# A change to a kernel

A Trainium2 kernel in Tile. Each change is traced through the code before it is run; then its result is given, and at the end why.

## The inputs

From the reference program:

~~~python
D_MODEL = 1024
BATCH = 1
SEQ = 2048
DEPTH = 1
A_HEADS = 8
A_HEAD_DIM = 64
A_WIDTH = A_HEADS * A_HEAD_DIM
DECAY_LORA = 64
ICLR_LORA = 64
DECAY_SCALE = 0.6065306597
GN_EPS = 64e-5
B_HEADS = 8
QK_NOPE_DIM = 64
QK_ROPE_DIM = 32
V_HEAD_DIM = 64
Q_LORA_RANK = 256
KV_LORA_RANK = 128
B_WIDTH = B_HEADS * V_HEAD_DIM
ROPE_THETA = 10000.0
Q_BLOCK = 128
NORM_EPS = 1e-6
N_BRANCHES = 2
SHIFT_COLS = 3 * A_WIDTH + DECAY_LORA + ICLR_LORA
IN_COLS = SHIFT_COLS + A_WIDTH + Q_LORA_RANK + KV_LORA_RANK + QK_ROPE_DIM + B_WIDTH + N_BRANCHES * D_MODEL
kernel_name = 'hybrid_rwkv7_mla_gated_block'
_drawn_inputs = setup_inputs
def setup_inputs(seed: int = 0) -> dict:
    key = jax.random.key(seed)
    ks = jax.random.split(key, 24)
    n = lambda i, shape, s=1.0: s * jax.random.normal(ks[i], shape, jnp.float32)
    x = n(0, (BATCH, SEQ, D_MODEL))
    positions = (jnp.arange(SEQ, dtype=jnp.int32)[None, :]
                 + jax.random.randint(ks[1], (BATCH, 1), 0, 1024, dtype=jnp.int32))
    return {
        'x': x,
        'positions': positions,
        'g_pre': 1.0 + n(2, (D_MODEL,), 0.05),
        'w_in': n(3, (D_MODEL, IN_COLS), D_MODEL ** -0.5),
        'b_gate': n(4, (N_BRANCHES * D_MODEL,), 0.01),
        'mu_shift': jax.random.uniform(ks[5], (SHIFT_COLS,), jnp.float32),
        'w0': n(6, (A_WIDTH,), 0.5),
        'w_decay_up': n(7, (DECAY_LORA, A_WIDTH), 0.1),
        'a0': n(8, (A_WIDTH,), 0.5),
        'w_iclr_up': n(9, (ICLR_LORA, A_WIDTH), 0.5 * ICLR_LORA ** -0.5),
        'k_k': 0.85 + n(10, (A_WIDTH,), 0.05),
        'k_a': 1.0 + n(11, (A_WIDTH,), 0.05),
        'r_k': n(12, (A_HEADS, A_HEAD_DIM), 0.1),
        'gn_gain': 1.0 + n(13, (A_WIDTH,), 0.05),
        'gn_bias': n(14, (A_WIDTH,), 0.01),
        'w_out_a': n(15, (A_WIDTH, D_MODEL), A_WIDTH ** -0.5),
        'g_q': 1.0 + n(16, (Q_LORA_RANK,), 0.05),
        'w_uq': n(17, (Q_LORA_RANK, B_HEADS * (QK_NOPE_DIM + QK_ROPE_DIM)), Q_LORA_RANK ** -0.5),
        'g_kv': 1.0 + n(18, (KV_LORA_RANK,), 0.05),
        'w_ukv': n(19, (KV_LORA_RANK, B_HEADS * (QK_NOPE_DIM + V_HEAD_DIM)), KV_LORA_RANK ** -0.5),
        'w_out_b': n(20, (B_WIDTH, D_MODEL), B_WIDTH ** -0.5),
        'w_o': n(21, (D_MODEL, D_MODEL), D_MODEL ** -0.5),
        'g_post': 1.0 + n(22, (D_MODEL,), 0.05),
    }
def setup_inputs(seed=0):
    import zlib
    import numpy as np
    out = dict(_drawn_inputs(seed))
    spreads = {}
    factors = {'b_gate': 8.0,
     'k_k': 48.352,
     'gn_bias': 64.0,
     'g_q': 8.0,
     'g_kv': 8.0,
     'w0': 3.061,
     'w_decay_up': 6.136,
     'w_iclr_up': 2.937,
     'k_a': 8.0,
     'r_k': 2.729,
     'gn_gain': 8.0}
    for name, (base, spread) in spreads.items():
        noise = np.random.default_rng([zlib.crc32(name.encode()), seed]).standard_normal(out[name].shape)
        drawn = base * np.exp(spread * noise) if base else spread * noise
        out[name] = __import__('jax').numpy.asarray(drawn.astype(out[name].dtype))
    for name, factor in factors.items():
        out[name] = (out[name] * factor).astype(out[name].dtype)
    return out
~~~

## The kernel

This version passes the check below. Parts that the changes do not touch are left out, as marked.

~~~python
import math
from contextlib import ExitStack
import concourse.bass as bass
import concourse.tile as tile
from concourse import mybir
from concourse.masks import make_identity
from concourse._compat import with_exitstack
F32 = mybir.dt.float32
F32R = mybir.dt.float32r
I32 = mybir.dt.int32
BF16 = mybir.dt.bfloat16
AF = mybir.ActivationFunctionType
ALU = mybir.AluOpType
AX = mybir.AxisListType
PSUM = bass.MemoryType.PSUM
DRAM = bass.MemoryType.DRAM
P = 128
D = 1024
KC = D // P
HD = 64
NP = 4
DS = 0.6065306597
GN_EPS = 64e-5
EPS = 1e-6
C_FEAT, C_ZA, C_CQ, C_CKV, C_KPE, C_ZB, C_G = 0, 1664, 2176, 2432, 2560, 2592, 3104
INV_FREQ = [1.0, 0.5623413324356079, 0.3162277638912201, 0.17782793939113617, 0.10000000149011612,
# ... lines 27 to 29 left out
TWO_PI = 2.0 * math.pi
MAGIC = 12582912.0
def f32r(ap):
    return ap.bitcast(F32R)
def f32(ap):
    return ap.bitcast(F32)
def seq(ap, n):
    return ap.rearrange("(r p) -> r p", p=n)
@with_exitstack
def hybrid_layer(ctx, tc, x, positions, g_pre, w_in, b_gate, mu_shift, w0, w_decay_up, a0, w_iclr_up, k_k, k_a,
                 r_k, gn_gain, gn_bias, w_out_a, g_q, w_uq, g_kv, w_ukv, w_out_b, w_o, g_post, out, dbg=None):
    nc = tc.nc
    V, A, G, PE = nc.vector, nc.scalar, nc.gpsimd, nc.tensor
    T = x.shape[0]
    NS = T // 512
    NT = T // P
    dbg = dbg or {}
    cp = ctx.enter_context(tc.tile_pool(name="cp", bufs=1))
    dr = ctx.enter_context(tc.tile_pool(name="dr", bufs=1, space=DRAM))
    init = ExitStack()
    ip = init.enter_context(tc.tile_pool(name="ip", bufs=1, side="right"))
    ident = cp.tile([P, P], F32, name="ident")
    make_identity(nc, ident)
    def const(name, shape, val, dt=F32):
        t = cp.tile(shape, dt, name=name)
        G.memset(f32(t) if dt == F32R else t, val)
        return t
    mask = const("mask", [P, P], 1.0)
    for r in range(2):
        G.affine_select(out=mask[r * HD:(r + 1) * HD, 0:HD], in_=mask[r * HD:(r + 1) * HD, 0:HD],
                        pattern=[[1, HD]], compare_op=ALU.is_gt, fill=0.0, base=0, channel_multiplier=-1)
        G.affine_select(out=mask[r * HD:(r + 1) * HD, HD:P], in_=mask[r * HD:(r + 1) * HD, HD:P],
                        pattern=[[1, HD]], compare_op=ALU.is_ge, fill=0.0, base=0, channel_multiplier=-1)
    nmask = const("nmask", [P, P], 0.0)
    G.affine_select(out=nmask, in_=nmask, pattern=[[-1, P]], compare_op=ALU.is_ge, fill=-1e30, base=0,
                    channel_multiplier=1)
    nmaskT = const("nmaskT", [P, P], 0.0)
    G.affine_select(out=nmaskT, in_=nmaskT, pattern=[[1, P]], compare_op=ALU.is_ge, fill=-1e30, base=0,
                    channel_multiplier=-1)
# ... lines 69 to 82 left out
    selr = cp.tile([P, NP + 2, P], F32R, name="selr")
    selw = ip.tile([P, P], F32, name="selw")
# ... lines 85 to 99 left out
        G.affine_select(out=nbias, in_=nbias, pattern=[[0, 1]], compare_op=ALU.not_equal, fill=EPS, base=-r,
                        channel_multiplier=1)
# ... lines 102 to 104 left out
        G.affine_select(out=losgn[32 * r:32 * r + 32], in_=losgn[32 * r:32 * r + 32], pattern=[[0, 1]],
                        compare_op=ALU.is_ge, fill=0.0, base=-16, channel_multiplier=1)
    rows = ip.tile([68, P], F32, name="rows")
# ... lines 108 to 115 left out
    NR = r0
    prm = cp.tile([P, NR], F32, name="prm")
    dv = cp.tile([P, 13 + 4 + 4 + 4 + 4 + 16], F32, name="dv")
    rstd_all = cp.tile([P, NT], F32, name="rstd_all")
    with tc.tile_pool(name="ps0", bufs=1, space=PSUM) as ps0:
        pp = ps0.tile([P, 512], F32, name="pp")
        PE.transpose(pp[:, :NR], rows[:NR, :], ident[:NR, :NR])
        A.copy(prm, pp[:, :NR])
    init.close()
    def col(name, i=0):
        return prm[:, at[name] + i:at[name] + i + 1]
    def cols(name, n):
        return prm[:, at[name]:at[name] + n]
    OMU, HW0, HA0, HKA, OKA, HBG = 0, 13, 17, 21, 25, 29
# ... lines 130 to 134 left out
    G.tensor_scalar(dv[:, HBG:HBG + 16], cols("bg", 16), 0.5, None, op0=ALU.mult)
    def dcol(o, i=0):
        return dv[:, o + i:o + i + 1]
    def dtile(name, shape, dt=F32):
        return dr.tile(shape, dt, name=name)
# ... lines 140 to 147 left out
    d_q = [dtile(f"d_q{i}", [2, HD, 32, 32]) for i in range(2)]
    d_lat = {(i, s): dtile(f"d_lat{i}_{s}", [P, 512]) for i in range(3) for s in range(NS)}
    d_rn = {s: dtile(f"d_rn{s}", [P, 512], F32R) for s in range(NS)}
    with tc.tile_pool(name="rp", bufs=1) as rp, tc.tile_pool(name="rps", bufs=1, space=PSUM) as rps:
        W = [P, NT, 16]
        posi = rp.tile([P, NT], I32, name="posi")
        nc.sync.dma_start(posi, positions.rearrange("(t p) -> p t", p=P), allow_slow_non_contiguous=True)
        posf = rp.tile([P, NT], F32, name="posf")
        V.tensor_copy(posf, posi)
        ifr = rp.tile([P, 16], F32, name="ifr")
        for i, v in enumerate(INV_FREQ):
            G.memset(ifr[:, i:i + 1], v)
        ang = rp.tile(W, F32, name="ang")
        V.tensor_tensor(ang, posf.unsqueeze(2).to_broadcast(W), ifr.unsqueeze(1).to_broadcast(W), op=ALU.mult)
        parts = []
        rest = ang
        for k, step in enumerate((65536.0, 64.0)):
            pt = rp.tile(W, F32, name=f"part{k}")
            m = MAGIC * step
            V.tensor_scalar(pt, rest, m, m, op0=ALU.add, op1=ALU.subtract)
            nr = rp.tile(W, F32, name=f"rest{k}")
# ... lines 169 to 172 left out
        frac = rp.tile(W, F32, name="frac")
        V.memset(frac, 0.0)
        tmp = rp.tile(W, F32, name="tmpa")
        tmp2 = rp.tile(W, F32, name="tmpb")
        def reduce_turns(t):
            V.tensor_scalar(tmp2, t, MAGIC, MAGIC, op0=ALU.add, op1=ALU.subtract)
            V.tensor_tensor(t, t, tmp2, op=ALU.subtract)
# ... lines 180 to 193 left out
        hpart = rp.tile(W, F32, name="hpart")
        V.tensor_scalar(hpart, rest, MAGIC / 1024.0, MAGIC / 1024.0, op0=ALU.add, op1=ALU.subtract)
        V.tensor_tensor(rest, rest, hpart, op=ALU.subtract)
# ... lines 197 to 203 left out
        V.tensor_scalar(tmp, rest, float(inv2pi), None, op0=ALU.mult)
        V.tensor_tensor(frac, frac, tmp, op=ALU.add)
        reduce_turns(frac)
        cs = rp.tile([P, NT, P], F32, name="cs")
        lim = math.pi * (1 - 2e-7)
        sin_t = rp.tile(W, F32, name="sin_t")
        cos_t = rp.tile(W, F32, name="cos_t")
        V.tensor_scalar(tmp, frac, TWO_PI, lim, op0=ALU.mult, op1=ALU.min)
        V.tensor_scalar(tmp, tmp, -lim, None, op0=ALU.max)
        A.activation(sin_t, tmp, AF.Sin)
        V.tensor_scalar(frac, frac, 0.25, None, op0=ALU.add)
        reduce_turns(frac)
        V.tensor_scalar(tmp, frac, TWO_PI, lim, op0=ALU.mult, op1=ALU.min)
# ... lines 217 to 223 left out
        for s in range(NS):
            pr = rps.tile([P, 512], F32, name="pr", tag="pr", bufs=2)
            for i in range(4):
                PE.transpose(pr[:, i * P:(i + 1) * P], cs[:, s * 4 + i, :], ident)
            rt = rp.tile([P, 512], F32, name="rt", tag="rt", bufs=2)
            A.copy(rt, pr)
            nc.sync.dma_start(d_rope[:, s * 512:(s + 1) * 512], rt)
    def load_xT(pool, psp, ptag, s, first):
        XH = [pool.tile([P, 4, 512], F32R, name=f"xh{k}", tag=f"xh{k}", bufs=1) for k in range(2)]
        XL = [pool.tile([P, 4, 512], F32R, name=f"xl{k}", tag=f"xl{k}", bufs=1) for k in range(2)]
        for i in range(4):
            tt = s * 4 + i
            xt = pool.tile([P, D], F32, name="xt", tag="xt", bufs=2)
            nc.sync.dma_start(xt, x[tt * P:(tt + 1) * P, :])
            if first:
                junk = pool.tile([P, D], BF16, name="xjunk", tag="xjunk", bufs=1)
                ss = pool.tile([P, 1], F32, name="xss", tag="xss", bufs=2)
# ... lines 241 to 244 left out
            for k in range(2):
                pt = psp.tile([P, 512], F32, name="xps", tag=ptag, bufs=2)
# ... lines 247 to 252 left out
        return XH, XL
    def split(hi, lo, src, ehi, elo):
        (ehi.copy if ehi is A else ehi.tensor_copy)(hi, src)
        elo.tensor_tensor(lo, src, f32(hi), op=ALU.subtract)
    def load_w(pool, src, nk, n, elo=None, bufs=3, tag="w", pieces=None):
        res = []
        for k0 in range(0, nk, 4):
            m = min(4, nk - k0)
            raw = pool.tile([P, m, P], F32, name=f"{tag}raw", tag=f"{tag}raw", bufs=2)
# ... lines 262 to 264 left out
            wh = pool.tile([P, m, P], F32R, name=f"{tag}h", tag=f"{tag}h", bufs=bufs)
            wl = pool.tile([P, m, P], F32R, name=f"{tag}l", tag=f"{tag}l", bufs=bufs)
            split(wh[:, :, 0:n], wl[:, :, 0:n], raw[:, :, 0:n], A, elo or G)
            res += [(wh[:, c, 0:n], wl[:, c, 0:n]) for c in range(m)]
        return res
    def mm3(ps, pairs):
        n = len(pairs)
        for i, ((lh, ll), (rh, rl)) in enumerate(pairs):
            PE.matmul(ps, lhsT=lh, rhs=rh, start=(i == 0), stop=False)
            PE.matmul(ps, lhsT=lh, rhs=rl, start=False, stop=False)
            PE.matmul(ps, lhsT=ll, rhs=rh, start=False, stop=(i == n - 1))
    def proj(ps, w, X):
        XH, XL = X
        mm3(ps, [(w[c], (XH[c // 4][:, c % 4, :], XL[c // 4][:, c % 4, :])) for c in range(KC)])
    g_rep = cp.tile([P, D], F32, name="g_rep")
    nc.sync.dma_start(g_rep, g_pre.rearrange("(o n) -> o n", o=1).to_broadcast([P, D]))
    with ExitStack() as st:
        sb = st.enter_context(tc.tile_pool(name="p1", bufs=1))
        pp = st.enter_context(tc.tile_pool(name="p1s", bufs=1, space=PSUM))
        lora = []
        for nm, wsrc, base in (("wd", w_decay_up, 0), ("wa", w_iclr_up, 64)):
            raw = sb.tile([P, 512], F32, name="lraw", tag="fsh", bufs=2)
            for r in range(2):
                nc.sync.dma_start(raw[r * HD:(r + 1) * HD, :], wsrc)
            w1 = sb.tile([P, 512], F32R, name=f"{nm}1", bufs=1)
            w2 = sb.tile([P, 512], F32R, name=f"{nm}2", bufs=1)
# ... lines 291 to 295 left out
        halo = sb.tile([P, 13], F32, name="halo")
        G.memset(halo, 0.0)
        Xinv = sb.tile([P, 16, HD], F32, name="Xinv")
        G.memset(Xinv, 0.0)
        def shift(ps, j):
            mf = sb.tile([P, 512], F32, name="mf", tag="mf", bufs=2)
            A.mul(mf, ps, col("mu", j))
            f = sb.tile([P, 512], F32, name="fsh", tag="fsh", bufs=2)
            V.scalar_tensor_tensor(f[:, 1:512], ps[:, 1:512], dcol(OMU, j), mf[:, 0:511], op0=ALU.mult, op1=ALU.add)
            V.scalar_tensor_tensor(f[:, 0:1], ps[:, 0:1], dcol(OMU, j), halo[:, j:j + 1], op0=ALU.mult, op1=ALU.add)
            G.tensor_copy(halo[:, j:j + 1], mf[:, 511:512])
            return f
        def wtile(c0, n=P):
            return load_w(sb, w_in[:, c0:c0 + n], KC, n)
        def pj():
            return pp.tile([P, 512], F32, name="pj", tag="pj", bufs=2)
        def proj_seg(s):
            X = load_xT(sb, pp, "pj", s, True)
            cols_ = slice(s * 512, (s + 1) * 512)
            ps = pj()
            proj(ps, wtile(1536), X)
            f = shift(ps, 12)
            A.activation(f[0:HD, :], f[0:HD, :], AF.Tanh)
            nc.sync.dma_start(d_wa[s], f)
            n2 = pp.tile([P, 512], F32, name="n2", tag="n2", bufs=1)
            for p in range(NP):
                ps = pj()
                proj(ps, wtile(512 + p * P), X)
                f = shift(ps, 4 + p)
                nc.sync.dma_start(d_f["k", p, s], f)
                sq = sb.tile([P, 512], F32, name="sq", tag="sq", bufs=2)
                A.activation(sq, f, AF.Square, scale=col("kk", p))
                PE.matmul(n2[32 * p:32 * p + 32, :], lhsT=s_hd, rhs=sq, start=True, stop=(p >= 2),
                          skip_group_check=True)
            for i, (c0, w) in enumerate(((C_CQ, 0), (C_CQ + P, 0), (C_CKV, 1))):
                ps = pj()
                proj(ps, wtile(c0), X)
                f = sb.tile([P, 512], F32, name="lat", tag="fsh", bufs=2)
                A.copy(f, ps)
                nc.sync.dma_start(d_lat[i, s], f)
                sq = sb.tile([P, 512], F32, name="sq", tag="sq", bufs=2)
                A.activation(sq, ps, AF.Square)
                PE.matmul(n2[32 * w:32 * w + 32, :], lhsT=(s_cq, s_kv)[w], rhs=sq, start=False, stop=(i >= 1),
                          skip_group_check=True)
            nr = sb.tile([P, 512], F32, name="nr", tag="sq", bufs=2)
            V.tensor_scalar(nr, n2, nbias[:, 0:1], 1e-24, op0=ALU.add, op1=ALU.max)
            A.activation(nr, nr, AF.Sqrt)
            V.reciprocal(nr, nr)
            nh = sb.tile([P, 512], F32R, name="nh", tag="mf", bufs=2)
            A.copy(nh, nr)
            R = sb.tile([P, 512], F32R, name="R", tag="R", bufs=1)
            V.scalar_tensor_tensor(R, f32(nh), losgn[:, 0:1], nr, op0=ALU.mult, op1=ALU.add)
# ... lines 348 to 352 left out
            rt = sb.tile([P, 512], F32, name="rtab", tag="mf", bufs=2)
            nc.sync.dma_start(rt[0:HD], d_rope[0:HD, cols_])
            ra = sb.tile([P, 512], F32, name="ra", tag="sq", bufs=2)
            rb = sb.tile([P, 512], F32, name="rb", tag="sq", bufs=2)
            V.tensor_tensor(ra[0:32], ps[0:32, :], rt[0:32, :], op=ALU.mult)
            V.tensor_tensor(rb[0:32], ps[32:64, :], rt[32:64, :], op=ALU.mult)
            kr = sb.tile([P, 2, 512], F32R, name="krt", tag="lhl", bufs=1)
# ... lines 360 to 362 left out
            for i in range(3):
                f = sb.tile([P, 512], F32, name="lat2", tag="fsh", bufs=2)
                nc.sync.dma_start(f, d_lat[i, s])
                bc = pj()
                PE.matmul(bc, lhsT=selr[:, NP + (i == 2), :], rhs=R, start=True, stop=True)
                g = col("gq", i) if i < 2 else col("gkv")
                V.scalar_tensor_tensor(f, f, g, bc, op0=ALU.mult, op1=ALU.mult)
                lhl = sb.tile([P, 2, 512], F32R, name="lhl", tag="lhl", bufs=1)
                split(lhl[:, 0, :], lhl[:, 1, :], f, A, G)
                G.dma_start(d_cq[s][:, i, :, :] if i < 2 else d_kv[s], lhl)
            for p in range(NP):
                for nm, c0, j in (("r", 0, 0), ("v", 1024, 8)):
                    ps = pj()
                    proj(ps, wtile(c0 + p * P), X)
                    f = shift(ps, j + p)
                    nc.sync.dma_start(d_f[nm, p, s], f)
        def uv_new():
            return sb.tile([P, 2, NP, HD], F32, name="uv", tag="uv", bufs=5)
        def elem(hs, uv0):
            s, o = hs // 2, (hs % 2) * 256
            cs_ = slice(o, o + 256)
            wat = sb.tile([P, 256], F32, name="wat", tag="wat", bufs=1)
            nc.sync.dma_start(wat, d_wa[s][:, cs_])
            Rn = sb.tile([P, 256], F32R, name="Rn", tag="Rn", bufs=1)
            G.dma_start(Rn, d_rn[s][:, cs_])
            hl = [sb.tile([P, 256], F32R, name=f"hl{k}", tag=f"hl{k}", bufs=1) for k in range(2)]
            for k in range(2):
                a_, b_ = slice(k * HD, (k + 1) * HD), slice((1 - k) * HD, (2 - k) * HD)
                G.tensor_copy(hl[k][a_, :], wat[a_, :])
                V.tensor_tensor(hl[k][b_, :], wat[a_, :], f32(hl[k][a_, :]), op=ALU.subtract)
            E = {"AR": [], "BT": [], "bvb": [], "BK": []}
            pcs = sb.tile([P, 4, NP], F32, name="pcs", tag="pcs", bufs=2)
            vts = []
            for p in range(NP):
                def t_(name, bufs=1, shape=(P, 256)):
                    return sb.tile(list(shape), F32, name=name, tag=name, bufs=bufs)
                kf, rf, vf = t_("kf", 2), t_("rf", 2), t_("vf", 5)
                for n_, f_ in (("k", kf), ("r", rf), ("v", vf)):
                    nc.sync.dma_start(f_, d_f[n_, p, s][:, cs_])
                vts.append(vf)
                wa = pp.tile([P, 2, 256], F32, name="wa", tag="z", bufs=2)
                for k in range(2):
                    w1, w2 = lora[k]
                    PE.matmul(wa[:, k, :], lhsT=w1[:, p * P:(p + 1) * P], rhs=hl[k], start=True, stop=False)
                    PE.matmul(wa[:, k, :], lhsT=w2[:, p * P:(p + 1) * P], rhs=hl[k], start=False, stop=True)
                th, ta = t_("th"), t_("ta")
                A.activation(th, wa[:, 0, :], AF.Tanh, scale=0.5, bias=dcol(HW0, p))
# ... lines 410 to 413 left out
                Pt = sb.tile([P, 4, HD + 1], F32, name="Pt", tag="Pt", bufs=1)
# ... lines 415 to 423 left out
                rn = pp.tile([P, 512], F32, name="rn", tag="z", bufs=2)
# ... lines 425 to 427 left out
                AR = sb.tile([P, 4, P], F32, name="AR", tag="AR", bufs=8)
# ... lines 429 to 433 left out
                BK = sb.tile([P, 4, P], F32, name="BK", tag="BK", bufs=4)
                lo, hi = slice(0, HD), slice(HD, P)
                V.tensor_tensor(BK[lo, :, 0:HD], v4(kk)[lo], v4(Pi)[lo], op=ALU.mult)
                V.tensor_tensor(BK[hi, :, 0:HD], v4(u)[hi], v4(Pi)[hi], op=ALU.mult)
                G.tensor_tensor(BK[lo, :, HD:P], v4(u)[lo], v4(Pi)[lo], op=ALU.mult)
                G.tensor_tensor(BK[hi, :, HD:P], v4(kk)[hi], v4(Pi)[hi], op=ALU.mult)
                V.scalar_tensor_tensor(rf, rf, col("rk", p), u, op0=ALU.mult, op1=ALU.mult)
                bo = pp.tile([P, 512], F32, name="bo", tag="z", bufs=2)
                PE.matmul(bo[:, 0:256], lhsT=blk1, rhs=rf, start=True, stop=True)
                bv = sb.tile([P, 256], F32, name="bv", tag="bv", bufs=6)
                V.tensor_tensor(bv, bo[:, 0:256], vf, op=ALU.mult)
                G.tensor_scalar(bv, bv, col("gb", p), None, op0=ALU.add)
                bs = sb.tile([P, 4, P], F32, name="bs", tag="bs", bufs=1)
                G.tensor_tensor(bs, BK, Pt[:, :, HD:HD + 1].to_broadcast([P, 4, P]), op=ALU.mult)
                pb = pp.tile([P, 512], F32, name="pb", tag="z", bufs=2)
                for c in range(4):
                    PE.transpose(pb[:, c * P:(c + 1) * P], bs[:, c, :], ident)
                BT = sb.tile([P, 4, P], F32, name="BT", tag="BT", bufs=4)
                A.copy(BT.rearrange("p c t -> p (c t)"), pb)
                E["AR"].append(AR)
                E["BK"].append(BK)
                E["BT"].append(BT)
                E["bvb"].append(bv)
            uvs = []
            for c in range(4):
                uvs.append(uv_new() if c else uv0)
            for i in range(2):
                pv = pp.tile([P, NP, P], F32, name="pv", tag="z", bufs=2)
                for p in range(NP):
                    PE.transpose(pv[:, p, :], vts[p][:, i * P:(i + 1) * P], ident)
                for c2 in range(2):
                    for h in range(2):
                        dst = uvs[2 * i + c2][(1 - h) * HD:(2 - h) * HD, h, :, :]
                        src = pv[c2 * HD:(c2 + 1) * HD, :, h * HD:(h + 1) * HD]
                        if h == 0:
                            A.copy(dst, src)
                        else:
                            V.tensor_copy(dst, src)
            E["uv"] = uvs
            E["pcs"] = pcs
            return E
        def zinv(hs, E):
            Zm = sb.tile([P, 2, 16, P], F32, name="Zm", tag="Zm", bufs=1)
            mb = mask.unsqueeze(1).to_broadcast([P, 4, P])
            for p in range(NP):
                for h in range(2):
                    b = slice(h * HD, (h + 1) * HD)
                    pz = pp.tile([P, 4, P], F32, name="pz", tag="z", bufs=2)
                    for c in range(4):
                        PE.matmul(pz[:, c, :], lhsT=E["BK"][p][b, c, :], rhs=E["AR"][p][b, c, :], start=True, stop=True)
                    V.tensor_tensor(Zm[:, h, 4 * p:4 * p + 4, :], pz, mb, op=ALU.mult)
            Qg = sb.tile([HD, 32, 32], F32, name="Qg", tag="Qg", bufs=1)
            dq = d_q[hs % 2]
            for j in range(2):
                for h in range(2):
                    r = slice(h * HD + 32 * j, h * HD + 32 * j + 32)
                    q = slice(j * 32 + h * 16, j * 32 + h * 16 + 16)
                    nc.sync.dma_start(dq[0, q].rearrange("u r n -> r u n"), Zm[r, h, :, 32 * j:32 * j + 32])
            nc.sync.dma_start(Qg, dq[0])
            tq = sb.tile([HD, 256], F32, name="tq", tag="tq", bufs=1)
            for s_ in range(1, 31):
                n = 31 - s_
                t3 = tq[:, 0:s_ * n].rearrange("p (r n) -> p r n", r=s_)
                V.tensor_tensor(t3, Qg[:, 0:s_, s_:s_ + 1].to_broadcast([HD, s_, n]),
                                Qg[:, s_:s_ + 1, s_ + 1:32].to_broadcast([HD, s_, n]), op=ALU.mult)
                V.tensor_tensor(Qg[:, 0:s_, s_ + 1:32], Qg[:, 0:s_, s_ + 1:32], t3, op=ALU.add)
            G.memset(Qg.rearrange("p r n -> p (r n)")[:, 0:1024:33], 1.0)
            X = Xinv
            nc.sync.dma_start(dq[1], Qg)
            for h in range(2):
                for j in range(2):
                    r = slice(h * HD + 32 * j, h * HD + 32 * j + 32)
                    q = slice(j * 32 + h * 16, j * 32 + h * 16 + 16)
                    nc.sync.dma_start(X[r, :, 32 * j:32 * j + 32], dq[1, q].rearrange("u r n -> r u n"))
            XT = sb.tile([P, 16, 32], F32, name="XT", tag="XT", bufs=1)
            for h in range(2):
                V.transpose(XT[h * HD:h * HD + 32], X[h * HD:h * HD + 32, :, 0:32])
            pf = pp.tile([P, 16, 32], F32, name="pf", tag="z", bufs=2)
            for u in range(16):
                for h in range(2):
                    b = h * HD
                    PE.matmul(pf[b + 32:b + 64, u, :], lhsT=Zm[b:b + 32, h, u, 32:64], rhs=XT[b:b + 32, u, :],
                              start=True, stop=True)
            FT = sb.tile([P, 16, 32], F32, name="FT", tag="FT", bufs=1)
            for h in range(2):
                A.copy(FT[h * HD + 32:h * HD + 64], pf[h * HD + 32:h * HD + 64])
            px = pp.tile([P, 16, 32], F32, name="px", tag="z", bufs=2)
            for u in range(16):
                for h in range(2):
                    b = h * HD
                    PE.matmul(px[b:b + 32, u, :], lhsT=FT[b + 32:b + 64, u, :], rhs=X[b + 32:b + 64, u, 32:64],
                              start=True, stop=True)
            for h in range(2):
                A.copy(X[h * HD:h * HD + 32, :, 32:64], px[h * HD:h * HD + 32])
            for p in range(NP):
                for h in range(2):
                    b = slice(h * HD, (h + 1) * HD)
                    G.tensor_copy(Zm[b, h, 4 * p:4 * p + 4, 0:HD], E["AR"][p][b, :, 0:HD])
            E["Zm"], E["X"] = Zm, X
        def chain(hs, E, nxt):
            Zm, X, uvs, pcs = E["Zm"], E["X"], E["uv"], E["pcs"]
            s, o = hs // 2, (hs % 2) * 256
            Y = [pp.tile([P, 2, NP, HD], F32, name=f"Y{h}", tag=f"Y{h}", bufs=1) for h in range(2)]
            for c in range(4):
                uv = uvs[c]
                i, t0 = c // 2, (c % 2) * HD
                ch = pp.tile([P, 2, NP, HD], F32, name="ch", tag="ch", bufs=1)
                for p in range(NP):
                    for h in range(2):
                        PE.matmul(ch[h * HD:(h + 1) * HD, 0, p, :], lhsT=Zm[:, h, 4 * p + c, 0:HD], rhs=uv[:, h, p, :],
                                  start=True, stop=True)
                rs = sb.tile([P, NP, HD], F32, name="rs", tag="rs", bufs=2)
# ... lines 546 to 551 left out
                sp = sb.tile([P, NP, HD], F32, name="sp", tag="sp", bufs=2)
# ... lines 553 to 561 left out
                for p in range(NP):
                    for h in range(2):
                        b = slice(h * HD, (h + 1) * HD)
                        PE.matmul(ch[b, 0, p, :], lhsT=E["BT"][p][:, c, b], rhs=uv[:, h, p, :], start=True, stop=True)
                nu = uvs[c + 1] if c < 3 else nxt
                if nu is not None:
                    for h in range(2):
                        b = slice(h * HD, (h + 1) * HD)
                        V.tensor_tensor(nu[b, h], ch[b, 0], sp[b], op=ALU.add)
                for h in range(2):
                    for p in range(NP):
                        PE.matmul(Y[h][t0:t0 + HD, i, p, :], lhsT=Zm[:, h, 4 * p + c, HD:P], rhs=uv[:, h, p, :],
                                  start=False, stop=(p == NP - 1 and c >= 2), skip_group_check=True)
            ys = []
            for i in range(2):
                y = sb.tile([P, NP, 2, HD], F32, name="y", tag="y", bufs=2)
                for h in range(2):
                    A.copy(y[:, :, h, :], Y[h][:, i])
                ys.append(y)
            pts = [pp.tile([P, 2, 2, P], F32, name="ypt", tag=f"Y{k}", bufs=1) for k in range(2)]
            for i in range(2):
                y = ys[i]
                yf = y.rearrange("p q h d -> p (q h) d")
                m16 = sb.tile([P, 8], F32, name="m16", tag="m16", bufs=2)
# ... lines 586 to 588 left out
                y2 = sb.tile([P, 8, HD], F32, name="y2", tag="y2", bufs=1)
                A.activation(y2, yf, AF.Square)
                v16 = sb.tile([P, 8], F32, name="v16", tag="v16", bufs=2)
                V.tensor_reduce(v16, y2, axis=AX.X, op=ALU.add)
                G.tensor_scalar(v16, v16, 1.0 / HD, GN_EPS, op0=ALU.mult, op1=ALU.add)
                G.tensor_tensor(v16, v16, mhalf[:, 0:8], op=ALU.pow)
                V.tensor_tensor(yf, yf, v16.unsqueeze(2).to_broadcast([P, 8, HD]), op=ALU.mult)
                for p in range(NP):
                    PE.transpose(pts[p // 2][:, p % 2, i, :], y[:, p].rearrange("p h d -> p (h d)"), ident)
            for p in range(NP):
                yo = sb.tile([P, 256], F32, name="yo", tag="yo", bufs=2)
                V.scalar_tensor_tensor(yo, pts[p // 2][:, p % 2].rearrange("p i t -> p (i t)"), col("gg", p),
                                       E["bvb"][p], op0=ALU.mult, op1=ALU.add)
                nc.sync.dma_start(d_ya[p, s][:, o:o + 256], yo)
        prev = None
        for s in range(NS):
            proj_seg(s)
            for hs in (2 * s, 2 * s + 1):
                uv0 = uv_new()
                if prev is not None:
                    chain(*prev, uv0)
                else:
                    for h in range(2):
                        G.memset(uv0[h * HD:(h + 1) * HD, h], 0.0)
                E = elem(hs, uv0)
                zinv(hs, E)
                prev = (hs, E)
        chain(*prev, None)
    if "stop1" in dbg:
        return
    scale = 1.0 / math.sqrt(96.0)
    with ExitStack() as st:
        sb = st.enter_context(tc.tile_pool(name="p2", bufs=1))
        pp = st.enter_context(tc.tile_pool(name="p2s", bufs=1, space=PSUM))
        kvl = sb.tile([P, 2, T], F32R, name="kvl")
        for s in range(NS):
            G.dma_start(kvl[:, :, s * 512:(s + 1) * 512], d_kv[s])
        rtab = sb.tile([P, T], F32, name="rtab2")
        nc.sync.dma_start(rtab[HD:P, :], d_rope[HD:P, :])
        KH = [sb.tile([P, T], F32R, name=f"KH{i}") for i in range(4)]
        KL = [sb.tile([P, T], F32R, name=f"KL{i}") for i in range(4)]
        k98 = sb.tile([P, 1], F32, name="k98")
        G.memset(k98, 0.0)
        G.memset(k98[96:128], 1.0)
        G.affine_select(out=k98, in_=k98, pattern=[[0, 1]], compare_op=ALU.is_ge, fill=0.0, base=97,
                        channel_multiplier=-1)
# ... lines 635 to 639 left out
        QH = [sb.tile([P, 512], F32R, name=f"QH{i}") for i in range(4)]
        QL = [sb.tile([P, 512], F32R, name=f"QL{i}") for i in range(4)]
        M4 = [sb.tile([P, 4, 32], F32, name=f"M4{i}") for i in range(2)]
# ... lines 643 to 646 left out
        osel = sb.tile([P, NS, HD], F32, name="osel")
# ... lines 648 to 651 left out
        bsel = sb.tile([P, NS, P], F32, name="bsel")
# ... lines 653 to 658 left out
        Vt = sb.tile([P, NT, 512], F32, name="Vt")
        wv3 = w_ukv.rearrange("k (h n) -> k h n", n=P)
        vraw = sb.tile([P, 8, HD], F32, name="vraw", tag="pt", bufs=6)
        nc.sync.dma_start(vraw, wv3[:, :, HD:P])
        vh = sb.tile([P, 512], F32R, name="vh", tag="pt", bufs=6)
        vl = sb.tile([P, 512], F32R, name="vl", tag="pt", bufs=6)
        split(vh, vl, vraw.rearrange("p h n -> p (h n)"), G, G)
        for t in range(NT):
            ps = pp.tile([P, 512], F32, name="pv2", tag="st", bufs=2)
# ... lines 668 to 671 left out
        for p in range(NP):
            kb0 = (p % 2) * 2
            kraw = sb.tile([P, 2, HD], F32, name="kraw", tag="kraw", bufs=2)
            nc.sync.dma_start(kraw, wv3[:, 2 * p:2 * p + 2, 0:HD])
            kwh = sb.tile([P, P], F32R, name="kwh", tag="kwh", bufs=2)
            kwl = sb.tile([P, P], F32R, name="kwl", tag="kwl", bufs=2)
            split(kwh, kwl, kraw.rearrange("p h n -> p (h n)"), G, G)
            for s in range(NS):
                ps = pp.tile([P, 512], F32, name="pk", tag="m1", bufs=1)
# ... lines 681 to 692 left out
            psum_s = pp.tile([P, 512], F32, name="psum_s", tag="sum", bufs=1)
            Ou = sb.tile([P, NS, 512], F32, name="Ou", tag="Ou", bufs=1)
            for g in range(NS):
                cqt = sb.tile([P, 2, 2, 512], F32R, name="cqt", tag="cqt", bufs=1)
# ... lines 697 to 700 left out
                for h in range(2):
                    q_h, q_l = QH[qi0 + h], QL[qi0 + h]
                    kh, kl = KH[kb0 + h], KL[kb0 + h]
                    ps = pp.tile([P, 512], F32, name="pq", tag="m1", bufs=1)
# ... lines 705 to 707 left out
                    ra = sb.tile([P, 512], F32, name="qra", tag="qra", bufs=1)
                    rb = sb.tile([P, 512], F32, name="qrb", tag="qrb", bufs=1)
# ... lines 710 to 713 left out
                    mx = sb.tile([P, 4, NS], F32, name="mx", tag="mx", bufs=2)
                    for j in range(4):
                        for c in range(g + 1):
                            w = 512 if c < g else (j + 1) * P
                            pm = pp.tile([P, 512], F32, name="pm", tag="mx", bufs=3)
# ... lines 719 to 723 left out
                    m1 = sb.tile([P, 4], F32, name="m1", tag="m1", bufs=2)
                    V.tensor_reduce(m1, mx[:, :, 0:g + 1], axis=AX.X, op=ALU.max)
                    mh = sb.tile([P, 4], F32R, name="mh", tag="mh", bufs=2)
# ... lines 727 to 731 left out
                    pn = pp.tile([P, 512], F32, name="pn", tag="m1", bufs=1)
# ... lines 733 to 735 left out
                po = pp.tile([P, 512], F32, name="po", tag="po", bufs=1)
                acc = [None, None]
                nk = 4 * g + 4
                for kb in range(nk):
# ... lines 740 to 742 left out
                    for h in range(2):
                        q_h, q_l = QH[qi0 + h], QL[qi0 + h]
                        kh, kl = KH[kb0 + h], KL[kb0 + h]
                        ps = pp.tile([P, 512], F32, name="pst", tag="st", bufs=2)
                        mm3(ps[:, q0:512], [((kh[:, ks_], kl[:, ks_]), (q_h[:, q0:512], q_l[:, q0:512]))])
                        if kb == 0:
                            pt = sb.tile([P, 512], F32, name="acc", tag=f"acc{h}", bufs=2)
                            acc[h] = pt
                        else:
                            pt = sb.tile([P, 512], F32, name="pt", tag="pt", bufs=6)
# ... lines 753 to 766 left out
            rec = sb.tile([P, 512], F32, name="rec", tag="rec", bufs=1)
            V.reciprocal(rec, psum_s)
            for g in range(NS):
                bc = pp.tile([P, 512], F32, name="bc2", tag="m1", bufs=1)
# ... lines 771 to 775 left out
    with ExitStack() as st:
        sb = st.enter_context(tc.tile_pool(name="p3", bufs=1))
        pp = st.enter_context(tc.tile_pool(name="p3s", bufs=1, space=PSUM))
        gp_rep = sb.tile([P, D], F32, name="gp_rep")
        nc.sync.dma_start(gp_rep, g_post.rearrange("(o n) -> o n", o=1).to_broadcast([P, D]))
        def pj():
            return pp.tile([P, 512], F32, name="pj3", tag="pj", bufs=2)
        def t_(name, bufs=2):
            return sb.tile([P, 512], F32, name=name, tag=name, bufs=bufs)
        for s in range(NS):
            X = load_xT(sb, pp, "tr", s, False)
            B = []
            for br, c0, dsrc in ((0, C_ZA, d_ya), (1, C_ZB, d_ob)):
                BH = sb.tile([P, NP, 512], F32R, name=f"BH{br}", tag=f"BH{br}", bufs=1)
                BL = sb.tile([P, NP, 512], F32R, name=f"BL{br}", tag=f"BL{br}", bufs=1)
# ... lines 791 to 801 left out
            MH = sb.tile([P, KC, 512], F32R, name="MH", tag="MH", bufs=1)
            ML = sb.tile([P, KC, 512], F32R, name="ML", tag="ML", bufs=1)
            for m in range(KC):
                prods = []
                for br, wsrc in ((0, w_out_a), (1, w_out_b)):
# ... lines 807 to 811 left out
                    po = pp.tile([P, 512], F32, name="py", tag="py", bufs=2)
                    wo = load_w(sb, wsrc[:, m * P:(m + 1) * P], NP, P)
                    BH, BL = B[br]
# ... lines 815 to 819 left out
            h2 = [sb.tile([P, D], F32, name=f"h2{i}", tag=f"h2{i}", bufs=1) for i in range(4)]
            ss = sb.tile([P, 4, 2], F32, name="ss3", tag="ss3", bufs=2)
            for n in range(2):
                ns_ = slice(n * 512, (n + 1) * 512)
                ws = []
                for c in range(KC):
                    raw = sb.tile([P, 512], F32, name="wfr", tag="wfr", bufs=2)
                    nc.sync.dma_start(raw, w_o[c * P:(c + 1) * P, ns_])
                    wh = sb.tile([P, 512], F32R, name="wfh", tag="wfh", bufs=8)
                    wl = sb.tile([P, 512], F32R, name="wfl", tag="wfl", bufs=8)
                    split(wh, wl, raw, A, V)
                    ws.append((wh, wl))
                for i in range(4):
                    po = pp.tile([P, 512], F32, name="pout", tag="py", bufs=2)
# ... lines 834 to 838 left out
            s4 = sb.tile([P, 4], F32, name="s4", tag="s4", bufs=2)
# ... lines 840 to 842 left out
            for i in range(4):
                tt = s * 4 + i
                xr = sb.tile([P, D], F32, name="xr", tag="xt", bufs=2)
# ... lines 846 to 849 left out
_INS = ['x', 'positions', 'g_pre', 'w_in', 'b_gate', 'mu_shift', 'w0', 'w_decay_up', 'a0', 'w_iclr_up', 'k_k', 'k_a',
        'r_k', 'gn_gain', 'gn_bias', 'w_out_a', 'g_q', 'w_uq', 'g_kv', 'w_ukv', 'w_out_b', 'w_o', 'g_post']
_FLAT = {'x': (2048, 1024), 'positions': (2048,), 'r_k': (512,)}
def kernel(**inputs):
# ... lines 854 to 858 left out
    for name in _INS:
# ... lines 860 to 863 left out
        args.append(nc.dram_tensor(f"in_{name}_dram", a.shape, mybir.dt.from_np(a.dtype), kind="ExternalInput").ap())
    args.append(nc.dram_tensor("out_0_dram", (2048, 1024), F32, kind="ExternalOutput").ap())
    with tile.TileContext(nc) as tc:
        hybrid_layer(tc, *args)
    r = _run(nc, [arrays], core_ids=[0])
    return r.results[0]["out_0_dram"].reshape(1, 2048, 1024)
~~~

## The check

Each version is built for the chip and then run in the instruction-level simulator with its race detector on. The run must end, and the outputs must be finite and agree with the reference within bounds. A version can fail by a data race, a semaphore race, a deadlock, NaN or inf, wrong values, a read of memory that it has not written, or a refusal by the build. The simulator fills memory that was never written with NaN and refuses most reads of bytes that still belong to an earlier tile. Tile gives a tile its slot at its first write; tiles of one tag take their slots in the order in which the code first writes them, while other ready work may be reordered; a deadlock over slots is found when the kernel is built. The race detector takes semaphore waits and drains, with what follows from them, as order. Queue order serves between TensorE's matmuls and transposes, except in the row-tile case below; on another engine it does not order a compute instruction's write after an earlier compute instruction's read, whatever the distance. It also counts as data races, when nothing orders them, two engines on one PSUM bank and 32-partition quadrant, reads included; two matmuls from different row tiles of one tiling mode into one bank and quadrant; and two Pool instructions in which different Q7 cores both read or both write the same 16 partitions, the cores being counted from each operand's start partition. A wait on an engine's compute instruction covers its earlier compute instructions. Most reads of SBUF or PSUM bytes last written under another tensor's name are refused, padding included.

## Change 1, to the kernel above

~~~diff
--- before.py
+++ after.py
@@ -33,6 +33,17 @@
     return ap.bitcast(F32R)
 def f32(ap):
     return ap.bitcast(F32)
+def weave(*streams):
+    live = []
+    for gen, n in streams:
+        live.append([0.0, 1.0 / max(n, 1), gen])
+    while live:
+        st = min(live, key=lambda t: t[0])
+        try:
+            next(st[2])
+            st[0] += st[1]
+        except StopIteration:
+            live.remove(st)
 def seq(ap, n):
     return ap.rearrange("(r p) -> r p", p=n)
 @with_exitstack
@@ -317,6 +328,7 @@
             f = shift(ps, 12)
             A.activation(f[0:HD, :], f[0:HD, :], AF.Tanh)
             nc.sync.dma_start(d_wa[s], f)
+            yield
             n2 = pp.tile([P, 512], F32, name="n2", tag="n2", bufs=1)
             for p in range(NP):
                 ps = pj()
@@ -327,6 +339,7 @@
                 A.activation(sq, f, AF.Square, scale=col("kk", p))
                 PE.matmul(n2[32 * p:32 * p + 32, :], lhsT=s_hd, rhs=sq, start=True, stop=(p >= 2),
                           skip_group_check=True)
+                yield
             for i, (c0, w) in enumerate(((C_CQ, 0), (C_CQ + P, 0), (C_CKV, 1))):
                 ps = pj()
                 proj(ps, wtile(c0), X)
@@ -337,6 +350,7 @@
                 A.activation(sq, ps, AF.Square)
                 PE.matmul(n2[32 * w:32 * w + 32, :], lhsT=(s_cq, s_kv)[w], rhs=sq, start=False, stop=(i >= 1),
                           skip_group_check=True)
+                yield
             nr = sb.tile([P, 512], F32, name="nr", tag="sq", bufs=2)
             V.tensor_scalar(nr, n2, nbias[:, 0:1], 1e-24, op0=ALU.add, op1=ALU.max)
             A.activation(nr, nr, AF.Sqrt)
@@ -360,6 +374,7 @@
             G.tensor_tensor(ra[0:32], ra[0:32], rb[0:32], op=ALU.add)
             split(kr[0:32, 0, :], kr[0:32, 1, :], ra[0:32], G, G)
             G.dma_start(d_kr[:, :, cols_], kr[0:32])
+            yield
             for i in range(3):
                 f = sb.tile([P, 512], F32, name="lat2", tag="fsh", bufs=2)
                 nc.sync.dma_start(f, d_lat[i, s])
@@ -376,9 +391,10 @@
                     proj(ps, wtile(c0 + p * P), X)
                     f = shift(ps, j + p)
                     nc.sync.dma_start(d_f[nm, p, s], f)
+                    yield
         def uv_new():
             return sb.tile([P, 2, NP, HD], F32, name="uv", tag="uv", bufs=5)
-        def elem(hs, uv0):
+        def elem(hs, E):
             s, o = hs // 2, (hs % 2) * 256
             cs_ = slice(o, o + 256)
             wat = sb.tile([P, 256], F32, name="wat", tag="wat", bufs=1)
@@ -390,16 +406,14 @@
                 a_, b_ = slice(k * HD, (k + 1) * HD), slice((1 - k) * HD, (2 - k) * HD)
                 G.tensor_copy(hl[k][a_, :], wat[a_, :])
                 V.tensor_tensor(hl[k][b_, :], wat[a_, :], f32(hl[k][a_, :]), op=ALU.subtract)
-            E = {"AR": [], "BT": [], "bvb": [], "BK": []}
-            pcs = sb.tile([P, 4, NP], F32, name="pcs", tag="pcs", bufs=2)
-            vts = []
+            pcs = E["pcs"]
             for p in range(NP):
                 def t_(name, bufs=1, shape=(P, 256)):
                     return sb.tile(list(shape), F32, name=name, tag=name, bufs=bufs)
                 kf, rf, vf = t_("kf", 2), t_("rf", 2), t_("vf", 5)
                 for n_, f_ in (("k", kf), ("r", rf), ("v", vf)):
                     nc.sync.dma_start(f_, d_f[n_, p, s][:, cs_])
-                vts.append(vf)
+                E["vf"].append(vf)
                 wa = pp.tile([P, 2, 256], F32, name="wa", tag="z", bufs=2)
                 for k in range(2):
                     w1, w2 = lora[k]
@@ -443,24 +457,46 @@
                 bv = sb.tile([P, 256], F32, name="bv", tag="bv", bufs=6)
                 V.tensor_tensor(bv, bo[:, 0:256], vf, op=ALU.mult)
                 G.tensor_scalar(bv, bv, col("gb", p), None, op0=ALU.add)
+                E["AR"].append(AR)
+                E["BK"].append(BK)
+                E["bvb"].append(bv)
+                yield
+        def zinv(hs, E, uv0):
+            Zm = sb.tile([P, 2, 16, P], F32, name="Zm", tag="Zm", bufs=1)
+            mb = mask.unsqueeze(1).to_broadcast([P, 4, P])
+            for p in range(NP):
+                for h in range(2):
+                    b = slice(h * HD, (h + 1) * HD)
+                    pz = pp.tile([P, 4, P], F32, name="pz", tag="z", bufs=2)
+                    for c in range(4):
+                        PE.matmul(pz[:, c, :], lhsT=E["BK"][p][b, c, :], rhs=E["AR"][p][b, c, :], start=True, stop=True)
+                    V.tensor_tensor(Zm[:, h, 4 * p:4 * p + 4, :], pz, mb, op=ALU.mult)
+                yield
+            Qg = sb.tile([HD, 32, 32], F32, name="Qg", tag="Qg", bufs=1)
+            dq = d_q[hs % 2]
+            for j in range(2):
+                for h in range(2):
+                    r = slice(h * HD + 32 * j, h * HD + 32 * j + 32)
+                    q = slice(j * 32 + h * 16, j * 32 + h * 16 + 16)
+                    nc.sync.dma_start(dq[0, q].rearrange("u r n -> r u n"), Zm[r, h, :, 32 * j:32 * j + 32])
+            nc.sync.dma_start(Qg, dq[0])
+            E["BT"] = []
+            for p in range(NP):
                 bs = sb.tile([P, 4, P], F32, name="bs", tag="bs", bufs=1)
-                G.tensor_tensor(bs, BK, Pt[:, :, HD:HD + 1].to_broadcast([P, 4, P]), op=ALU.mult)
+                G.tensor_tensor(bs, E["BK"][p], E["pcs"][:, :, p:p + 1].to_broadcast([P, 4, P]), op=ALU.mult)
                 pb = pp.tile([P, 512], F32, name="pb", tag="z", bufs=2)
                 for c in range(4):
                     PE.transpose(pb[:, c * P:(c + 1) * P], bs[:, c, :], ident)
                 BT = sb.tile([P, 4, P], F32, name="BT", tag="BT", bufs=4)
                 A.copy(BT.rearrange("p c t -> p (c t)"), pb)
-                E["AR"].append(AR)
-                E["BK"].append(BK)
                 E["BT"].append(BT)
-                E["bvb"].append(bv)
-            uvs = []
-            for c in range(4):
-                uvs.append(uv_new() if c else uv0)
+                if p % 2:
+                    yield
+            uvs = E["uv"] = [uv0] + [uv_new() for _ in range(3)]
             for i in range(2):
                 pv = pp.tile([P, NP, P], F32, name="pv", tag="z", bufs=2)
                 for p in range(NP):
-                    PE.transpose(pv[:, p, :], vts[p][:, i * P:(i + 1) * P], ident)
+                    PE.transpose(pv[:, p, :], E["vf"][p][:, i * P:(i + 1) * P], ident)
                 for c2 in range(2):
                     for h in range(2):
                         dst = uvs[2 * i + c2][(1 - h) * HD:(2 - h) * HD, h, :, :]
@@ -469,27 +505,6 @@
                             A.copy(dst, src)
                         else:
                             V.tensor_copy(dst, src)
-            E["uv"] = uvs
-            E["pcs"] = pcs
-            return E
-        def zinv(hs, E):
-            Zm = sb.tile([P, 2, 16, P], F32, name="Zm", tag="Zm", bufs=1)
-            mb = mask.unsqueeze(1).to_broadcast([P, 4, P])
-            for p in range(NP):
-                for h in range(2):
-                    b = slice(h * HD, (h + 1) * HD)
-                    pz = pp.tile([P, 4, P], F32, name="pz", tag="z", bufs=2)
-                    for c in range(4):
-                        PE.matmul(pz[:, c, :], lhsT=E["BK"][p][b, c, :], rhs=E["AR"][p][b, c, :], start=True, stop=True)
-                    V.tensor_tensor(Zm[:, h, 4 * p:4 * p + 4, :], pz, mb, op=ALU.mult)
-            Qg = sb.tile([HD, 32, 32], F32, name="Qg", tag="Qg", bufs=1)
-            dq = d_q[hs % 2]
-            for j in range(2):
-                for h in range(2):
-                    r = slice(h * HD + 32 * j, h * HD + 32 * j + 32)
-                    q = slice(j * 32 + h * 16, j * 32 + h * 16 + 16)
-                    nc.sync.dma_start(dq[0, q].rearrange("u r n -> r u n"), Zm[r, h, :, 32 * j:32 * j + 32])
-            nc.sync.dma_start(Qg, dq[0])
             tq = sb.tile([HD, 256], F32, name="tq", tag="tq", bufs=1)
             for s_ in range(1, 31):
                 n = 31 - s_
@@ -497,6 +512,8 @@
                 V.tensor_tensor(t3, Qg[:, 0:s_, s_:s_ + 1].to_broadcast([HD, s_, n]),
                                 Qg[:, s_:s_ + 1, s_ + 1:32].to_broadcast([HD, s_, n]), op=ALU.mult)
                 V.tensor_tensor(Qg[:, 0:s_, s_ + 1:32], Qg[:, 0:s_, s_ + 1:32], t3, op=ALU.add)
+                if s_ % 10 == 0:
+                    yield
             G.memset(Qg.rearrange("p r n -> p (r n)")[:, 0:1024:33], 1.0)
             X = Xinv
             nc.sync.dma_start(dq[1], Qg)
@@ -508,6 +525,7 @@
             XT = sb.tile([P, 16, 32], F32, name="XT", tag="XT", bufs=1)
             for h in range(2):
                 V.transpose(XT[h * HD:h * HD + 32], X[h * HD:h * HD + 32, :, 0:32])
+            yield
             pf = pp.tile([P, 16, 32], F32, name="pf", tag="z", bufs=2)
             for u in range(16):
                 for h in range(2):
@@ -530,6 +548,7 @@
                     b = slice(h * HD, (h + 1) * HD)
                     G.tensor_copy(Zm[b, h, 4 * p:4 * p + 4, 0:HD], E["AR"][p][b, :, 0:HD])
             E["Zm"], E["X"] = Zm, X
+            yield
         def chain(hs, E, nxt):
             Zm, X, uvs, pcs = E["Zm"], E["X"], E["uv"], E["pcs"]
             s, o = hs // 2, (hs % 2) * 256
@@ -572,6 +591,7 @@
                     for p in range(NP):
                         PE.matmul(Y[h][t0:t0 + HD, i, p, :], lhsT=Zm[:, h, 4 * p + c, HD:P], rhs=uv[:, h, p, :],
                                   start=False, stop=(p == NP - 1 and c >= 2), skip_group_check=True)
+                yield
             ys = []
             for i in range(2):
                 y = sb.tile([P, NP, 2, HD], F32, name="y", tag="y", bufs=2)
@@ -600,20 +620,56 @@
                 V.scalar_tensor_tensor(yo, pts[p // 2][:, p % 2].rearrange("p i t -> p (i t)"), col("gg", p),
                                        E["bvb"][p], op0=ALU.mult, op1=ALU.add)
                 nc.sync.dma_start(d_ya[p, s][:, o:o + 256], yo)
-        prev = None
-        for s in range(NS):
-            proj_seg(s)
-            for hs in (2 * s, 2 * s + 1):
-                uv0 = uv_new()
-                if prev is not None:
-                    chain(*prev, uv0)
+            yield
+        uvq = [uv_new()]
+        for h in range(2):
+            G.memset(uvq[0][h * HD:(h + 1) * HD, h], 0.0)
+        Es = {}
+        def new_E(hs):
+            Es[hs] = {"AR": [], "bvb": [], "BK": [], "vf": [],
+                      "pcs": sb.tile([P, 4, NP], F32, name="pcs", tag="pcs", bufs=2)}
+            return Es[hs]
+        def solve(hs):
+            E = Es.pop(hs)
+            yield from zinv(hs, E, uvq[0])
+            if hs + 1 < 2 * NS:
+                uvq[0] = uv_new()
+                nxt = uvq[0]
+            else:
+                nxt = None
+            yield from chain(hs, E, nxt)
+        NSOLVE = 17
+        def mixer(steps):
+            for ea, eb in steps:
+                if ea is None:
+                    yield from solve(eb)
+                elif eb is None:
+                    yield from elem(ea, new_E(ea))
                 else:
-                    for h in range(2):
-                        G.memset(uv0[h * HD:(h + 1) * HD, h], 0.0)
-                E = elem(hs, uv0)
-                zinv(hs, E)
-                prev = (hs, E)
-        chain(*prev, None)
+                    a, b = elem(ea, new_E(ea)), solve(eb)
+                    pat = "bbbbabbabbabbab"
+                    for ch in pat:
+                        if next({"a": a, "b": b}[ch], None) is not None:
+                            pass
+                        yield
+                    for g in (a, b):
+                        for _ in g:
+                            yield
+        for s in range(NS + 1):
+            if s == 0:
+                steps = []
+            elif s == 1:
+                steps = [(0, None), (1, 0)]
+            else:
+                steps = [(2 * s - 2, 2 * s - 3), (2 * s - 1, 2 * s - 2)]
+            if s == NS:
+                steps.append((None, 2 * NS - 1))
+            streams = []
+            if steps:
+                streams.append((mixer(steps), 40))
+            if s < NS:
+                streams.append((proj_seg(s), 17))
+            weave(*streams)
     if "stop1" in dbg:
         return
     scale = 1.0 / math.sqrt(96.0)
@@ -863,7 +919,7 @@
         arrays[f"in_{name}_dram"] = a
         args.append(nc.dram_tensor(f"in_{name}_dram", a.shape, mybir.dt.from_np(a.dtype), kind="ExternalInput").ap())
     args.append(nc.dram_tensor("out_0_dram", (2048, 1024), F32, kind="ExternalOutput").ap())
-    with tile.TileContext(nc) as tc:
+    with tile.TileContext(nc, schedule_with_timeline_sim=True) as tc:
         hybrid_layer(tc, *args)
     r = _run(nc, [arrays], core_ids=[0])
     return r.results[0]["out_0_dram"].reshape(1, 2048, 1024)
~~~

### Trace

1. The diff, hunk by hunk.
   - `weave` is new Python: it advances the generator with the least progress.
   - `proj_seg` gains yields: 1 + 4 + 3 + 1 + 8 = 17.
   - `elem` takes `E`, puts `vf` in it, and yields once per `p`. It no longer makes `bs`, `pb`, `BT` or `uvs`.
   - `zinv` now makes `bs` (bufs=1), `pb` (tag "z", bufs=2), `BT` (bufs=4), the uv tiles (bufs=5) and `pv` (tag "z"), and scales by `E["pcs"]` instead of `Pt`.
   - `chain` yields 4 + 1 times.
   - The driver is replaced by `new_E`, `solve`, `mixer` and the `s` loop, which runs `elem(hs+1)` inside `solve(hs)` by the pattern "bbbbabbabbabbab".
   - The tile context gets `schedule_with_timeline_sim=True`.
   - No `bufs` value changes.
   - Partly left out are hybrid_layer's own body, chain, elem, kernel, load_w, load_xT and proj_seg.

2. Does each `elem` read DRAM that has been written? At s=0 only `proj_seg(0)` runs. At s=1 the steps are (0, None) and (1, 0), both elem calls on segment 0. At s=2 they are (2, 1) and (3, 2), elem calls on segment 1. At s=4 they are (6, 5), (7, 6) and (None, 7), with no projection. Every `d_f`, `d_wa` and `d_rn` read is on segment s-1, written in full by the previous trip of the loop. Order holds through the DRAM tiles' dependencies.

3. Is the replaced operand of `bs` legal and written? `E["pcs"][:, :, p:p + 1]` is [P, 4, 1], broadcast to [P, 4, P], all in SBUF, on Pool. The lines that write `pcs` are left out, as are the ones that fill `Pt`'s last column, so equality of the two is not visible. The tile was already read by `chain` through `E["pcs"]`, and its two slots serve hs and hs+1. Nothing printed contradicts the substitution.

4. Counts for `mixer`. Generator a (`elem`) yields 4 times. Generator b yields 4 (the `pz` loop) + 2 (BT) + 3 (s_ = 10, 20, 30) + 1 (XT) + 1 (end) = 11 in `zinv`, then 5 in `chain`. The pattern has 11 b and 4 a. The traced order of code is therefore:
   - b1-b4: `pz` for p = 0..3
   - a: elem p0
   - b5, b6: BT for 0, 1 and 2, 3
   - a: elem p1
   - b7: uv, `pv`, solve to 10
   - b8: solve to 20
   - a: elem p2
   - b9, b10: solve to 30, then XT
   - a: elem p3
   - b11: `pf`, `px`
   
   After these, all of `chain(hs)` runs. The `None` test inside the loop has no effect on instructions.

5. BK has 4 slots. Elem p0 of hs+1 writes a fifth BK before the code reaches `bs` of p=0, which reads the first. Does this lock? The first `bs` needs only BK[0], `pcs` and its own slot, and no "z" tile, so it is ready work that may be scheduled ahead of the new BK. The `pz` matmuls that read BK[0] are earlier still. The new BK then gets its slot. The "z" tile `bo` of p0 depends on `rf` and `u`, not on BK. This one resolves.

6. The vf tag has 5 slots. Elem(1) p0 takes the fifth. Elem p1 needs vf[0] of hs=0, which both `pv` tiles in b7 read. Order on tag z is wa1, rn1, bo1, pv0, pv1. `bo1` is held until `V.tensor_tensor(bv, bo[:, 0:256], vf, op=ALU.mult)`, which waits for the new vf. One z slot remains, and pv0 and then pv1 pass through it, as their readers only copy into uv tiles. After pv1 vf[0] is free, so this is tight but moves.

7. uv has 5 slots: uv0 plus three for hs, and one `nxt` written in the chain. The previous four are finished by the previous chain. AR has 8 slots: four for hs and four for hs+1. Both counts fit.

8. bv has 6 slots: `bv = sb.tile([P, 256], F32, name="bv", tag="bv", bufs=6)`. Its last reader is in the tail of `chain`: `E["bvb"][p], op0=ALU.mult, op1=ALU.add`. Formerly `chain(*prev, uv0)` was traced before the next `elem`, so the readers preceded the new writers. Now take hs=0 at s=1:
   - elem(0): bv tiles 0..3.
   - elem(1) p0, p1: tiles 4, 5. All six slots are taken.
   - elem(1) p2: tile 6, which needs tile 0's slot.
   - elem(1) p3: tile 7, which needs tile 1's slot.
   
   Tile 0 is released only after `yo` of p=0 in `chain(0)`. Can that `yo` be pulled ahead of bv 6, as `bs` was in step 5?

9. Following what chain(0) needs: `yo` reads `pts`, transposes of `y`, copied from `Y`, whose matmuls read Zm and uv. `chain` unpacks `X = E["X"]`. The line that uses X lies in the left-out lines 546 to 551, between the `ch` matmuls and `sp`, the only span where the solved inverse can enter. X is finished by `A.copy(X[h * HD:h * HD + 32, :, 32:64], px[...])`. `px` multiplies FT, which copies `pf`. Both are tag "z", bufs=2.

10. Order on tag z from elem p2 on: wa2, rn2, bo2, wa3, rn3, bo3, pf, px. By hand:
    - wa2 and rn2 are taken and freed by their readers.
    - bo2 is written by the `blk1` matmul. Its only reader is the write of bv 6, which is blocked, so z slot one is held.
    - wa3 and rn3 pass through slot two.
    - bo3 takes slot two. Its reader is the write of bv 7, blocked behind bv 6 and needing tile 1.
    - pf, the next first write on z, finds both slots held.
    
    Reordering other ready work does not help, since first writes on a tag keep code order and pf comes after bo3.

11. The cycle: pf waits for a z slot; the slots wait for bv 6 and bv 7; bv 6 waits for `yo` p=0 of chain(0); that waits for X, so for px, so for pf. Should something stall elem p3 earlier, pf is still behind bo3 and the cycle stands. `proj_seg` uses only tags pj and n2 in PSUM, so its position in `weave` changes nothing. The timeline option alters priorities, not slot counts.

12. Remaining places. PSUM banks are z 2, pj 2, n2 1, ch 1, Y0 and Y1 2, which makes 8 as before. Tags sq, mf and fsh are used only by `proj_seg` in the mixed phase. `Xinv` is single, and `zinv(hs+1)` comes after all of `chain(hs)`, so its dependencies are tracked in order.

13. Weighing: steps 2 to 7 and 12 leave nothing failing in view. Steps 8 to 11 give a slot cycle in the first mixed step, solve(0) with elem(1), on every schedule, met at build time before any value or race can show. The part resting on unseen lines is only that the chain reads X. The forecast is a deadlock over slots.

Verdict before the run: it deadlocks (chance of passing: 7 in 100).

### Result

The version deadlocked.

~~~text
DeadlockException: Deadlock detected!
Tile bs_3581 (needed by I-3582, InstTensorTensor from kernel.py::486) is waiting for a slot of tag 'bs' (without tag= or offset=, a tile's tag is its name) of pool 'p1' (bufs=1); all of that tag's slots are held by bs_3572.
Tile bv_2290 (needed by I-2291, InstTensorTensor from kernel.py::458) is waiting for a slot of tag 'bv' (without tag= or offset=, a tile's tag is its name) of pool 'p1' (bufs=6); all of that tag's slots are held by bv_1475, bv_1659, bv_1706, bv_1801, bv_2002, bv_2138.
Tile Pt_3626 (needed by I-3627, InstMemset from kernel.py::429) is waiting for a slot of tag 'Pt' (without tag= or offset=, a tile's tag is its name) of pool 'p1' (bufs=1); all of that tag's slots are held by Pt_3490.
Tile kf_3811 (needed by I-3814, InstDMACopy from kernel.py::415) is waiting for a slot of tag 'kf' (without tag= or offset=, a tile's tag is its name) of pool 'p1' (bufs=2); all of that tag's slots are held by kf_3472, kf_3608.
Tile Rn_4623 (needed by I-4624, InstDMACopy from kernel.py::403) is waiting for a slot of tag 'Rn' (without tag= or offset=, a tile's tag is its name) of pool 'p1' (bufs=1); all of that tag's slots are held by Rn_3464.
Tile pf_2455 (needed by I-2456, InstMatmult from kernel.py::533) is waiting for a slot of tag 'z' of pool 'p1s' (bufs=2); all of that tag's slots are held by bo_2288, bo_2450.
Tile hl0_4625 (needed by I-4627, InstTensorCopy from kernel.py::407) is waiting for a slot of tag 'hl0' (without tag= or offset=, a tile's tag is its name) of pool 'p1' (bufs=1); all of that tag's slots are held by hl0_3466.
Tile hl1_4626 (needed by I-4629, InstTensorCopy from kernel.py::407) is waiting for a slot of tag 'hl1' (without tag= or offset=, a tile's tag is its name) of pool 'p1' (bufs=1); all of that tag's slots are held by hl1_3467.
[cut]
~~~

## Trying a fix

Steps 8 to 11 found this: `bv_2290` is bv tile 6 of that count, `bo_2288` and `bo_2450` are bo2 and bo3, and `pf_2455` is the first `pf`. Let tag bv supply eight slots. The same count found no second such tag; the printed message is cut.

~~~diff
--- before.py
+++ after.py
@@ -455,5 +455,5 @@
                 bo = pp.tile([P, 512], F32, name="bo", tag="z", bufs=2)
                 PE.matmul(bo[:, 0:256], lhsT=blk1, rhs=rf, start=True, stop=True)
-                bv = sb.tile([P, 256], F32, name="bv", tag="bv", bufs=6)
+                bv = sb.tile([P, 256], F32, name="bv", tag="bv", bufs=8)
                 V.tensor_tensor(bv, bo[:, 0:256], vf, op=ALU.mult)
                 G.tensor_scalar(bv, bv, col("gb", p), None, op0=ALU.add)
@@ -533,5 +533,5 @@
                     PE.matmul(pf[b + 32:b + 64, u, :], lhsT=Zm[b:b + 32, h, u, 32:64], rhs=XT[b:b + 32, u, :],
                               start=True, stop=True)
-            FT = sb.tile([P, 16, 32], F32, name="FT", tag="FT", bufs=1)
+            FT = sb.tile([P, 16, 32], F32, name="FT", tag="XT", bufs=1)
             for h in range(2):
                 A.copy(FT[h * HD + 32:h * HD + 64], pf[h * HD + 32:h * HD + 64])
~~~

Eight slots hold `bv` for both half segments, so `bo` drains and `pf` gets its slot. The added 2 KiB per partition could overflow SBUF, so `FT` takes the slot of `XT`. The `pf` matmuls end the use of `XT` before `FT` is copied, and every partition read from `FT` is written first. The new schedule may still expose a race or a value fault that the deadlock hid; that risk looks modest. Chance of passing: 82 in 100.

The patched version passed the check.

The run confirms that the two edits together end the deadlock; the patched version was not run on a chip. The eight-slot `bv` cures the fault, and the interleaving is kept. Moving `FT` to tag `XT` offsets the 2 KiB but was not tested alone, so whether SBUF needed it is unproven. It gives up separate slots. It should add no order that matters, since the next `XT` reads an `Xinv` that is refilled only after the reads of the old one. That the refill follows the `px` matmuls for every byte rests on `chain`'s reads of X, and these are in left-out lines.

## Why change 1 failed

The rule, stated under The check, is that tiles of one tag are first written in the order of the code; besides, a tile keeps its slot until its last access has run. Here `bo2` and `bo3` were written but could not be read, because their reader writes `bv` tiles that had no slot, so they kept both slots of tag z from `pf`, the next first write on that tag.

Before the change, `chain(*prev, uv0)` was traced ahead of `elem(hs, uv0)`. The `yo` readers of the old `bv` tiles therefore came first, and six slots were enough.

On a chip. The build stops while the instructions are being ordered, so no program exists and nothing reaches a chip.

The trace in hindsight. Steps 8 to 11 decided it. One statement does not hold: step 9 calls lines 546 to 551 "the only span where the solved inverse can enter", but lines 553 to 561 of `chain`, after `sp`, are left out too, so the print does not show in which span X is read. The forecast does not depend on it: the `ch` matmuls read `Zm[:, h, 4 * p + c, 0:HD]`, which a copy from `AR` overwrites, and that copy must follow the reads of Zm by the `pf` matmuls. That closes the cycle on printed lines.

Recounted: `proj_seg` yields 17, `zinv` 11, the pattern has 11 b and 4 a, and PSUM uses 8 banks.

Step 10's claim that wa3 and rn3 pass is confirmed by `bo_2450` holding a slot. Step 6's tight `vf` order is confirmed by `bv_2138` having its slot. Step 3's doubt about `pcs` against `Pt` is settled by the patched version, which keeps that operand and passes.

To carry over. When generators interleave a producer ahead of the consumer that frees its slots, list each tag's first writes in traced order. Check whether PSUM tiles whose readers wait on a full SBUF tag can fill a PSUM tag that the consumer itself still needs.
